# A change to a kernel

A Trainium2 kernel in raw Bass for eight cores. Each change is traced through the code before it is run; then its result is given, and at the end why.

## The inputs

From the reference program:

~~~python
D_MODEL = 1024
BATCH = 32
SEQ = 256
DEPTH = 2
DEC_BATCH = 8
DEC_SEQ = 2048
PAST_LEN = 512
GRID_W = 64
N_MIXERS = 2
N_CONV_LAYERS = (DEPTH + 1) // 2
N_ATTN_LAYERS = DEPTH // 2
HEAD_DIM = 128
N_HEADS = D_MODEL // HEAD_DIM
N_KV_HEADS = 2
QKV_DIM = (N_HEADS + 2 * N_KV_HEADS) * HEAD_DIM
D_FF = 2816
CONV_WIDTH = 3
Q_BLOCK = 128
ROPE_THETA = 10000.0
EPS = 1e-6
kernel_name = "hybrid_diffusion_conv_gqa_step"
def setup_inputs(seed: int = 0) -> dict:
    key = jax.random.key(seed)
    ks = jax.random.split(key, 24)
    def nrm(k, shape, scale):
        return jax.random.normal(k, shape, jnp.float32) * scale
    def gain(k, shape):
        return 1.0 + 0.05 * jax.random.normal(k, shape, jnp.float32)
    kv_shape_dec = (DEC_BATCH, N_ATTN_LAYERS, PAST_LEN, N_KV_HEADS, HEAD_DIM)
    return {
        'x_prompt': nrm(ks[0], (BATCH, SEQ, D_MODEL), 1.0),
        'x_sample': nrm(ks[1], (DEC_BATCH, DEC_SEQ, D_MODEL), 1.0),
        'cache_k': nrm(ks[2], kv_shape_dec, 1.0),
        'cache_v': nrm(ks[3], kv_shape_dec, 1.0),
        'c': nrm(ks[4], (DEC_BATCH, D_MODEL), 1.0),
        'c_ctx': nrm(ks[5], (D_MODEL,), 1.0),
        'mod_w': nrm(ks[6], (DEPTH, D_MODEL, 6 * D_MODEL), 0.5 * D_MODEL ** -0.5),
        'mod_b': nrm(ks[7], (DEPTH, 6 * D_MODEL), 0.02),
        'norm_mix_pre': gain(ks[8], (DEPTH, D_MODEL)),
        'norm_mix_post': gain(ks[9], (DEPTH, D_MODEL)),
        'norm_ffn_pre': gain(ks[10], (DEPTH, D_MODEL)),
        'norm_ffn_post': gain(ks[11], (DEPTH, D_MODEL)),
        'conv_w_in': nrm(ks[12], (N_CONV_LAYERS, D_MODEL, 3 * D_MODEL), D_MODEL ** -0.5),
        'conv_k': nrm(ks[13], (N_CONV_LAYERS, CONV_WIDTH, D_MODEL), 0.5),
        'conv_w_out': nrm(ks[14], (N_CONV_LAYERS, D_MODEL, D_MODEL), D_MODEL ** -0.5),
        'attn_w_qkv': nrm(ks[15], (N_ATTN_LAYERS, D_MODEL, QKV_DIM), D_MODEL ** -0.5),
        'attn_q_gain': gain(ks[16], (N_ATTN_LAYERS, HEAD_DIM)),
        'attn_k_gain': gain(ks[17], (N_ATTN_LAYERS, HEAD_DIM)),
        'attn_w_o': nrm(ks[18], (N_ATTN_LAYERS, N_HEADS * HEAD_DIM, D_MODEL), (N_HEADS * HEAD_DIM) ** -0.5),
        'ffn_w_up': nrm(ks[19], (DEPTH, D_MODEL, 2 * D_FF), D_MODEL ** -0.5),
        'ffn_conv': nrm(ks[20], (DEPTH, CONV_WIDTH, 2 * D_FF), 0.5),
        'ffn_w_down': nrm(ks[21], (DEPTH, D_FF, D_MODEL), D_FF ** -0.5),
    }
~~~

## The kernel

This version passes the check below. Parts that the changes do not touch are left out, as marked.

~~~python
import numpy as np
from contextlib import ExitStack
import concourse.bass as bass
import concourse.mybir as mybir
from concourse.bass_utils import run_bass_kernel_spmd
F32 = mybir.dt.float32
BF16 = mybir.dt.bfloat16
ALU = mybir.AluOpType
AF = mybir.ActivationFunctionType
D = 1024
KC = 8
DFF = 2816
NCF = 22
# ... lines 14 to 24 left out
P_QG = P_FCK + 264
# ... lines 26 to 28 left out
P_N = P_EPS + 1
# ... lines 30 to 34 left out
ROPE = "pe"
STAT = "dve"
STATN = "pe"
KEEP = 2
SCR = True
XD = ()
# ... lines 41 to 46 stand in the diff
SSQ = "act"
SPLIT = False
SPLIT2 = False
LATE = 60
EARLY = 40
def c_act(n, ptr=0):
    return 0.17 + n * 0.000833 + 0.09 * ptr
def c_dve(n):
    return 0.16 + n / 960.0
def c_dve2(n):
    return 0.13 + n / 1920.0
def c_pool(n):
    return 0.15 + n * 0.0022
def c_mm(count, n, passes=1):
    return count * max(n * passes / 2400.0 + 0.0025, 0.034)
class Tile:
    def __init__(self, pool, n, at=None):
        self.at = at
        self.pool = pool
        self.n = n
        self.slot = None
        self.ops = []
        self.todo = 0
class Slots:
    def __init__(self, name, count, reserve=0, psum=False, fifo=False):
        self.name = name
        self.count = count
        self.reserve = reserve
        self.psum = psum
        self.fifo = fifo
        self.owner = [None] * count
        self.queue = []
    def pick(self, n, when, need=0, at_=None):
        free = [o is None or o.todo == 0 for o in self.owner]
        best = None
        for s in range(0, self.count - n + 1, n):
            if not all(free[s:s + n]) or (at_ is not None and s not in at_):
                continue
# ... lines 85 to 91 left out
            key = (max(at + 0.13, when) if at else when, at > 0 and buddy, at)
# ... lines 93 to 104 left out
class Prog:
# ... lines 106 to 120 left out
        self.ops = []
    def op(self, e, fn, reads=(), writes=(), cost=0.3, table=None, dma=0, out=False):
        o = Op()
        o.e, o.fn, o.cost, o.table, o.dma, o.out = e, fn, cost, table, dma, out
        o.idx = o.prio = len(self.ops)
        deps = {}
        o.new = []
        o.tiles = []
        for key in list(reads) + list(writes):
            if isinstance(key, Tile):
                if key not in o.tiles:
                    o.tiles.append(key)
                    if not key.ops:
                        o.new.append(key)
                        key.pool.queue.append(key)
                    key.ops.append(o)
                    key.todo += 1
        for r in reads:
            w = self.lastw.get(r)
            if w is not None:
                deps[w.idx] = w
            if isinstance(r, Tile) and r.pool.psum:
                for x in self.readers.get(r, ()):
                    if x.e != e:
                        deps[x.idx] = x
        for k in writes:
            w = self.lastw.get(k)
            if w is not None:
                deps[w.idx] = w
            for x in self.readers.get(k, ()):
                deps[x.idx] = x
        for r in reads:
            self.readers.setdefault(r, []).append(o)
        for k in writes:
            self.lastw[k] = o
            self.readers[k] = []
        deps.pop(o.idx, None)
        o.deps = list(deps.values())
        o.users = []
        o.left = len(o.deps)
        for x in o.deps:
            x.users.append(o)
        o.ready = 0.0
        o.start = None
        self.ops.append(o)
        return o
    def dma(self, q, out, in_, nbytes, reads=(), writes=(), is_output=False):
        return self.op(q, lambda e: e.dma_start(out=out() if callable(out) else out, in_=in_() if callable(in_) else in_),
                       reads, writes, cost=0.55 if q == "pool" else 0.06, dma=nbytes, out=is_output)
    LAT = 0.13
    def schedule(self):
# ... lines 172 to 175 left out
        ops = self.ops
# ... lines 177 to 179 left out
        total = len(ops)
        while len(order) < total:
            while head < total and ops[head].start is not None:
                head += 1
            lim = min(total, head + self.WINDOW)
            while added < lim:
                o = ops[added]
                if o.left == 0:
                    cand[o.e].append(o)
                added += 1
            best = None
            for e, cs in cand.items():
                pick = None
                f = free[e]
                for o in cs:
                    st = o.ready if o.ready > f else f
                    ok = True
                    for t in o.new:
                        p = t.pool
                        if t.at is None and p.queue[0] is not t and (p.fifo or p.room() - t.n < p.reserve):
                            ok = False
                            break
                        got = p.pick(t.n, st, p.spare(t), t.at)
                        if got is None:
                            ok = False
                            break
                        if got[2] + self.LAT > st and got[2] > 0:
                            st = got[2] + self.LAT
                    if not ok:
                        continue
                    key = (st, o.prio)
                    if e == "act" and o.table is not None and o.table != table:
                        key = (st + 0.6, o.prio)
                    if pick is None or key < pick[0]:
                        pick = (key, o, st)
                if pick is not None and (best is None or pick[0] < best[0]):
                    best = pick
            if best is None:
                raise RuntimeError("schedule stuck at %d: %s" % (head, [(o.idx, o.e, [(t.pool.name, t.pool.room(), t.pool.queue[0] is t) for t in o.new]) for cs in cand.values() for o in cs][:12]))
            _, o, st = best
            e = o.e
            cand[e].remove(o)
            extra = []
            for t in o.new:
                _, s, _ = t.pool.pick(t.n, st, t.pool.spare(t), t.at)
                for i in range(s, s + t.n):
                    old = t.pool.owner[i]
                    if old is not None:
                        extra += old.ops
                    t.pool.owner[i] = t
                t.slot = s
                t.pool.queue.remove(t)
            if extra:
                last = {}
                for x in extra:
                    if x.dma:
                        last[x.idx] = x
                    elif x.e not in last or last[x.e].start < x.start:
                        last[x.e] = x
                o.deps = o.deps + list(last.values())
            for t in o.tiles:
                t.todo -= 1
            o.start = st
            cost = o.cost
            if e == "act" and o.table is not None and o.table != table:
                table = o.table
                cost += 1.3
            free[e] = st + cost
            if o.dma:
                b = max(st + cost + 0.8, dma_free)
# ... lines 250 to 265 left out
    def emit(self):
# ... lines 267 to 270 left out
        for o in self.order:
# ... lines 272 to 294 left out
            ins = o.fn(eng)
            if o.dma:
                ins.then_inc(self.sems[k], 16)
                cnt[k] += 16
                o.ev = (k, cnt[k])
            else:
                ins.then_inc(self.sems[e], 1)
# ... lines 302 to 304 left out
        have = waited["sp"]
        for o in self.order:
            if o.out:
                sk, v = o.ev
                if have.get(sk, 0) < v:
                    self.engs["sp"].wait_ge(self.sems[sk], v)
                    have[sk] = v
def run(gen):
    for _ in gen:
# ... lines 314 to 317 left out
    side = iter(side)
    credit = 0.0
    alive = True
    for _ in main:
# ... lines 322 to 330 left out
        for _ in side:
# ... lines 332 to 335 left out
def build_program():
    nc = bass.Bass("TRN2", target_bir_lowering=False)
    def din(name, shape):
        return nc.dram_tensor(name, list(shape), F32, kind="ExternalInput").ap()
    def dout(name, shape):
        return nc.dram_tensor(name, list(shape), F32, kind="ExternalOutput").ap()
# ... lines 342 to 346 left out
    wqk = din("wqk", [10, 128, KC * 128])
# ... lines 348 to 350 left out
    wdn = din("wdn", [2, 8, 128, NCF * 128])
# ... lines 352 to 354 left out
    rrot = din("rrot", [128, 128]) if ROPE != "dma" else None
    wds = nc.dram_tensor("wds", [2, 8, 128, NCF * 128], BF16, kind="Internal").ap() if SCR else None
# ... lines 357 to 359 left out
    with ExitStack() as es:
        P = Prog(nc, es)
        def sb(name, cols, dt):
            return es.enter_context(nc.sbuf_tensor(name, [128, cols], dt))
        NW, NEV, NFB, NSQ = 3, 8, 4, 4
# ... lines 365 to 367 left out
        w_t = sb("wsl", NW * 3072, BF16)
# ... lines 369 to 371 left out
        par_t = sb("par", P_N, F32)
        ones_t = sb("ones", 128, BF16)
        ones32_t = sb("ones32", 128, F32)
        id_t = sb("id", 128, BF16)
        rq_t = sb("rq", 17, F32)
        rrot_t = sb("rrotsb", 128, F32) if ROPE != "dma" else None
# ... lines 378 to 383 left out
        ax_t = sb("ax", NCF, BF16)
# ... lines 385 to 391 left out
        par = par_t[:]
        ones = ones_t[:]
# ... lines 394 to 397 left out
        PA = Slots("A", 6, reserve=1, psum=True)
        PB = Slots("B", 2, reserve=1, psum=True)
        W = Slots("W", 3 * NW, fifo=True)
        EV = Slots("EV", NEV, reserve=1)
        FB = Slots("FB", 2, reserve=1)
        TM = Slots("TM", 2, reserve=1)
        SQ = Slots("SQ", NSQ, reserve=1)
        def psv(t, c0=0, n=512):
            o = (t.slot + (6 if t.pool is PB else 0)) * 512 + c0
            return ps_t[:, o:o + n]
        def wv3(t, inner, nk=KC):
            return w_t[:, t.slot * 1024:t.slot * 1024 + nk * inner].rearrange("p (k n) -> p k n", n=inner)
        def evv(t, c0=0, n=512):
            return ev_t[:, t.slot * 512 + c0:t.slot * 512 + c0 + n]
        def fbv(t, c0=0, n=512):
            o = (t.slot + (2 if t.pool is TM else 0)) * 512 + c0
            return fb_t[:, o:o + n]
        def sqv(t, n=512):
            return sq_t[:, t.slot * 512:t.slot * 512 + n]
        def two(v):
# ... lines 418 to 426 stand in the diff
            return t
        def recast(l, after):
            for m in range(8):
                P.dma("pool", wds[l, m], wdn[l, m], NCF * 128 * 768, reads=after(m), writes=[("wds", l, m)])
        P.dma("sp", par, params, P_N * 512, writes=["par"])
        def load_x(ui, after=(), cts=(0, 1), q="sp"):
            for ct in cts:
                hb = 2 * ui + ct
                for kc in range(0, KC, XP):
                    P.dma(q, h[:, hb, kc:kc + XP, :], x_in[:, hb, kc:kc + XP, :], 262144 * XP,
                          reads=list(after), writes=[("h", k, hb) for k in range(kc, kc + XP)])
        load_x(0, cts=(0,) if START2 else (0, 1))
        P.op("dve", lambda e: e.memset(ones, 1.0), writes=["ones"])
        P.op("dve", lambda e: e.memset(ones32_t[:], 1.0), writes=["ones32"])
        P.op("act", lambda e: e.activation(out=silu_t[:], in_=par[:, P_CVEC:P_CVEC + 16], func=AF.Silu),
# ... lines 442 to 444 left out
        def mod_gen(l, parts, homes=()):
# ... lines 446 to 448 left out
            for part in parts:
                pt_ = Tile(PB, 1)
                for bi in range(4):
                    blk = part * 4 + bi
                    if homes:
                        c0 = homes.pop(0) * 1024
                        w3 = ra[:, c0:c0 + 2048].rearrange("p (k n) -> p k n", n=256)
# ... lines 456 to 458 left out
                    else:
                        wt = load_w(modw[l, blk], KC * 256)
                        wk = [wt]
                        wf = lambda wt=wt: wv3(wt, 256)
                    def f(e, wf=wf, pt_=pt_, bi=bi):
                        w3 = wf()
                        for j in range(2):
                            for kc in range(KC):
                                ins = e.matmul(psv(pt_, 4 * bi + 2 * j, 2), w3[:, kc, j * 128:(j + 1) * 128],
                                               silu_t[:, kc * 2:kc * 2 + 2], start=(kc == 0), stop=(kc == KC - 1))
                        return ins
# ... lines 470 to 481 left out
                if spec is not None:
                    ai, which, isA = spec
                    for v in range(2):
                        src = mv[:, part * 8:(part + 1) * 8, v]
# ... lines 486 to 514 left out
        def rstd(ss, dst, view, n, dim, extra=()):
            P.op("act", lambda e: e.activation(out=view(dst, 0, n), in_=psv(ss, 0, n), func=AF.Ln, bias=eps_ap, scale=1.0 / dim),
                 reads=[ss, "par"], writes=[dst], cost=c_act(n, 1), table="le")
            P.op("act", lambda e: e.activation(out=view(dst, 0, n), in_=view(dst, 0, n), func=AF.Exp, scale=-0.5),
                 reads=[dst], writes=[dst], cost=c_act(n), table="le")
        u_alt = a3[:, 8:16, :]
        def UK(ct, alt=False):
            if alt:
                return [("ra", 2 * (8 + kc) + ct) for kc in range(KC)]
            return [("u", kc, ct) for kc in range(KC)]
# ... lines 525 to 537 left out
        def norm_gen(U, l, ai, bpart, alt=False, first=False, split=False, by="pe", sq="act"):
            mv, cf = mvs[l], cfs[l]
            ud = u_alt if alt else u
            for ct in range(2):
# ... lines 542 to 560 left out
                for kc in range(KC):
# ... lines 562 to 566 left out
                    A, B = cf[:, ai, kc, U.v:U.v + 1], mv[:, bpart * 8 + kc, U.v:U.v + 1]
# ... lines 568 to 578 left out
        def norm_stats(U, out):
            for ct in range(2):
                ht = 2 * U.ui + ct
                ss = Tile(PB, 1)
# ... lines 583 to 593 left out
        def norm_apply(U, l, ai, bpart, rss, split=False):
            mv, cf = mvs[l], cfs[l]
            for ct in range(2):
                ht = 2 * U.ui + ct
                rs = rss[ct]
                for kc in range(KC):
# ... lines 600 to 602 left out
                    A, B = cf[:, ai, kc, U.v:U.v + 1], mv[:, bpart * 8 + kc, U.v:U.v + 1]
                    dst = u[:, kc, ct * 512:(ct + 1) * 512]
# ... lines 605 to 614 left out
        def proj_post_gen(U, l, gi, nk, wsrc, rhs_fn, rkeys, last=False, fix=False, ypos=None):
            cf = cfs[l]
            xt = Tile(PA, 1) if fix else None
# ... lines 618 to 642 left out
            for ci, ct in enumerate(U.cts):
                ss = Tile(PB, 1)
                ys = {}
                back = ci == 1 and nk > KC
                for mi, m in enumerate(reversed(range(KC)) if back else range(KC)):
                    if ci == 1 and m in kept:
                        wt = kept[m]
                    else:
                        wt = load_w(wsrc(m), nk * 128)
                        if nk == KC or m >= KC - KEEP:
                            kept[m] = wt
                    b = Tile(PA, 1)
                    cuts = [0, nk // 2, nk] if nk > 8 else [0, nk]
                    if ci == 0 and m < 3 and nk == 8 and gi == 1 and l == 0:
                        cuts = [0, 6, 8]
                    if ci == 0 and m < 3 and nk > 8:
                        cuts = [0, nk // 2, nk - 2, nk]
                    for k0, k1 in zip(cuts[:-1], cuts[1:]):
                        def f(e, k0=k0, k1=k1, b=b, wt=wt, ct=ct):
                            w3 = wv3(wt, 128, nk)
# ... lines 663 to 669 stand in the diff
                            w3 = wv3(wt, 128, nk)
# ... lines 671 to 677 stand in the diff
                        yv = lambda y=y: two(evv(y))
                        yk = [y]
                    elif pos[1] == 2:
                        c0 = pos[0] * 1024
                        v = ra[:, c0:c0 + 1024].bitcast(F32)
                        yv = lambda v=v: two(v)
# ... lines 684 to 703 left out
        def fix_column(l, gi, xt, last):
            cf = cfs[l]
            P.op("act", lambda e: e.activation(out=sx_t[:], in_=psv(xt, 0, 8), func=AF.Square), reads=[xt], writes=["sx"], cost=0.2)
            P.op("dve", lambda e: e.tensor_tensor(out=hx_t[:, 0:8], in0=psv(xt, 0, 8), in1=cf[:, gi, :, 0], op=ALU.mult),
                 reads=[xt, ("coef", l, gi, 0)], writes=["hx"], cost=0.17)
            sx = Tile(PB, 1)
            def f(e):
                for m in range(KC):
                    ins = e.matmul(psv(sx, 0, 1), ones, sx_t[:, m:m + 1], start=(m == 0), stop=(m == KC - 1))
                return ins
            P.op("pe", f, reads=["sx", "ones"], writes=[sx], cost=c_mm(8, 1))
            P.op("act", lambda e: e.activation(out=hx_t[:, 8:9], in_=psv(sx, 0, 1), func=AF.Ln, bias=eps_ap, scale=1.0 / D),
                 reads=[sx, "par"], writes=["hr"], cost=0.27, table="le")
            P.op("act", lambda e: e.activation(out=hx_t[:, 8:9], in_=hx_t[:, 8:9], func=AF.Exp, scale=-0.5),
                 reads=["hr"], writes=["hr"], cost=0.2, table="le")
            hk = [("h", m, 1) for m in range(KC)]
            P.op("dve", lambda e: e.scalar_tensor_tensor(out=h[:, 1, :, 511], in0=hx_t[:, 0:8], scalar=hx_t[:, 8:9], in1=h[:, 1, :, 511],
                                                         op0=ALU.mult, op1=ALU.add), reads=["hx", "hr"] + hk, writes=hk, cost=0.17)
# ... lines 722 to 737 stand in the diff
            q = lambda: fbv(t, 128, 2 * nch).rearrange("p (j c) -> p j c", j=2)
            kb = lambda j: kj(j).unsqueeze(1).broadcast_to([128, 2, nch])
            rk, qk = ("fr", id(t)), ("fq", id(t))
            P.op("dve", lambda e: e.tensor_tensor(out=r(), in0=src[:, 0:2, :], in1=kb(0), op=ALU.mult),
                 reads=[t, spat, "par"], writes=[rk], cost=0.25)
            for j in (1, 2):
                P.op("dve", lambda e, j=j: e.tensor_tensor(out=q(), in0=src[:, j:j + 2, :], in1=kb(j), op=ALU.mult),
                     reads=[t, spat, "par"], writes=[qk], cost=0.25)
                P.op("dve", lambda e: e.tensor_tensor(out=r(), in0=r(), in1=q(), op=ALU.add),
                     reads=[t, rk, qk], writes=[rk], cost=0.25)
            return t, r, rk
        def conv_in_gen(U, alt, pre={}):
            ck = lambda j, i: par[:, P_CK + j * 8 + i:P_CK + j * 8 + i + 1]
            for i in range(8):
                wt = pre[i] if i in pre else load_w(win[i], KC * 384)
# ... lines 753 to 759 stand in the diff
                mm_pair(Tx, wt, 384, 256, alt)
                P.op("dve", lambda e, Tx=Tx, csb=csb: e.tensor_tensor(out=evv(csb, 0, 1024), in0=evv(csb, 0, 1024), in1=psv(Tx, 0, 1024), op=ALU.mult),
                     reads=[Tx, csb], writes=[csb], cost=c_dve(1024))
                Tb = Tile(PA, 2)
                mm_pair(Tb, wt, 384, 0, alt)
                P.op("act", lambda e, i=i, csb=csb, rc=rc: e.activation(out=evv(rc, 0, 1024), in_=evv(csb, 0, 1024), func=AF.Copy, scale=ck(1, i)),
                     reads=[csb, "par"], writes=[rc], cost=c_act(1024, 1))
                for j, d in ((0, -1), (2, 1)):
                    def f(e, i=i, csb=csb, rc=rc, j=j, d=d):
                        src, _ = taps(evv(csb, 0, 1024), U, d)
                        _, dst = taps(evv(rc, 0, 1024), U, d)
                        return e.scalar_tensor_tensor(out=dst, in0=src, scalar=ck(j, i), in1=dst, op0=ALU.mult, op1=ALU.add)
                    P.op("dve", f, reads=[csb, rc, "par"], writes=[rc], cost=c_dve(1024))
                P.op("dve", lambda e, i=i, rc=rc, Tb=Tb: e.tensor_tensor(out=a3[:, i, :], in0=evv(rc, 0, 1024), in1=psv(Tb, 0, 1024), op=ALU.mult),
                     reads=[rc, Tb], writes=G(i * 1024, (i + 1) * 1024), cost=c_dve(1024))
# ... lines 775 to 782 left out
            if U is S1:
                allk = [("cb", o, i) for o in (0, 2) for i in range(8)]
                P.op("dve", lambda e: e.tensor_copy(out=hx_t[:, 10:11], in_=cb[:, 0, 0:1]), reads=allk, writes=["cball"], cost=0.1)
                t, r, rk = boundary(8, lambda j: par[:, P_CK + j * 8:P_CK + j * 8 + 8], cb, "cball", None)
                P.op("dve", lambda e: e.tensor_tensor(out=ax_t[:, 0:8], in0=r()[:, 0, :], in1=bb[:, 0, :], op=ALU.mult),
                     reads=[t, rk], writes=["ax"], cost=0.16)
                P.op("dve", lambda e: e.tensor_tensor(out=a3[:, 0:8, 0], in0=r()[:, 1, :], in1=bb[:, 1, :], op=ALU.mult),
                     reads=[t, rk], writes=[k for i in range(8) for k in G(i * 1024, i * 1024 + 512)], cost=0.16)
        def AK(k, ct):
            return G(k * 1024 + ct * 512, k * 1024 + (ct + 1) * 512)
        def rhs_a(k, ct):
            return a3[:, k, ct * 512:(ct + 1) * 512]
        def conv_out_gen(U):
            return proj_post_gen(U, 0, 1, KC, lambda m: wout[m], rhs_a, AK, fix={"S0": None, "S1": True}.get(U.name, False), ypos=YP[("conv", U.name)])
        def ffn_in_gen(U, l):
            fck = lambda j, s, c: par[:, P_FCK + l * 132 + j * 44 + s * 22 + c: P_FCK + l * 132 + j * 44 + s * 22 + c + 1]
            for c in range(NCF):
                wt = load_w(wup[l, c], KC * 256)
# ... lines 801 to 807 stand in the diff
                         reads=[T, "par"], writes=[ev], cost=c_act(1024, 1))
                    if U.sample:
                        c0, o = (1022, 0) if U is S0 else (0, 2)
                        P.op("act", lambda e, T=T, s=s, c=c, c0=c0, o=o: e.activation(out=zb[:, o:o + 2, s * 22 + c], in_=psv(T, c0, 2), func=AF.Copy),
                             reads=[T], writes=[("zb", o, s * 22 + c)], cost=0.2)
                    for j, d in ((0, -1), (2, 1)):
                        def f(e, ev=ev, T=T, s=s, c=c, j=j, d=d):
                            src, _ = taps(psv(T, 0, 1024), U, d)
                            _, dst = taps(evv(ev, 0, 1024), U, d)
                            return e.scalar_tensor_tensor(out=dst, in0=src, scalar=fck(j, s, c), in1=dst, op0=ALU.mult, op1=ALU.add)
                        P.op("dve", f, reads=[T, ev, "par"], writes=[ev], cost=c_dve(1024))
                    if s == 0:
                        P.op("act", lambda e, ev=ev: e.activation(out=evv(ev, 0, 1024), in_=evv(ev, 0, 1024), func=AF.Silu),
                             reads=[ev], writes=[ev], cost=c_act(1024), table="silu")
                P.op(MUL if c < NCF - 2 else "dve", lambda e, c=c, g=evs[0], p_=evs[1]: e.tensor_tensor(out=a3[:, c, :], in0=evv(g, 0, 1024), in1=evv(p_, 0, 1024), op=ALU.mult),
                     reads=evs, writes=G(c * 1024, (c + 1) * 1024), cost=c_dve(1024) if MUL == "dve" else c_pool(1024))
                yield
            if U is S1:
                allk = [("zb", o, i) for o in (0, 2) for i in range(44)]
                P.op("dve", lambda e: e.tensor_copy(out=hx_t[:, 10:11], in_=zb[:, 0, 0:1]), reads=allk, writes=["zball"], cost=0.1)
                t, r, rk = boundary(44, lambda j: par[:, P_FCK + l * 132 + j * 44:P_FCK + l * 132 + (j + 1) * 44], zb, "zball", None)
                P.op("act", lambda e: e.activation(out=r()[:, :, 0:22], in_=r()[:, :, 0:22], func=AF.Silu),
                     reads=[t, rk], writes=[rk], cost=0.25, table="silu")
                P.op("dve", lambda e: e.tensor_tensor(out=ax_t[:, 0:22], in0=r()[:, 0, 0:22], in1=r()[:, 0, 22:44], op=ALU.mult),
                     reads=[t, rk], writes=["ax"], cost=0.16)
# ... lines 833 to 839 stand in the diff
        YP = {("conv", "S0"): full(range(8, 16)), ("conv", "P"): full(range(8, 16)),
              ("conv", "S1"): full(range(16, 22)) + half([4, 6]),
              ("wo", "S1"): [None] * 6 + half([4, 6]),
              ("wo", "S0"): [None] + full(range(15, 22)),
              ("wo", "P"): full(range(14, 22))}
        for l_ in range(2):
# ... lines 846 to 848 left out
        qb = a3[:, 0:8, :]
# ... lines 850 to 855 left out
        tab = ra[:, TB0:TB0 + 4096].bitcast(F32).rearrange("p (a t) -> p a t", a=2)
# ... lines 857 to 862 left out
        TK = G(TB0, TB0 + 4096)
        att_scale = float(128 ** -0.5)
        qg = par[:, P_QG:P_QG + 1]
# ... lines 866 to 871 left out
        def qk_gen(U, wt, hd, ct):
            kbase = (PAST + U.h0) if U.sample else 0
            if hd >= 8:
                j = hd - 8
                dst = kt[:, j, kbase + ct * 512:kbase + (ct + 1) * 512]
                dk = KK(j, kbase + ct * 512, 512)
                so = None if U.sample else k_out[:, j, ct * 512:(ct + 1) * 512]
                gain = kg
            else:
                dst = qb[:, hd, ct * 512:(ct + 1) * 512]
                dk = AK(hd, ct)
# ... lines 883 to 885 left out
            def f(e):
                w3 = wv3(wt, 128)
                for kc in range(KC):
                    ins = e.matmul(psv(b), w3[:, kc, :], u[:, kc, ct * 512:(ct + 1) * 512], start=(kc == 0), stop=(kc == KC - 1))
                return ins
# ... lines 891 to 893 left out
            ss = Tile(PB, 1)
            P.op("pe", lambda e: e.matmul(psv(ss), ones, sqv(s), start=True, stop=True), reads=[s, "ones"], writes=[ss], cost=c_mm(1, 512))
            X = Tile(EV, 1)
# ... lines 897 to 901 left out
            Y = Tile(EV, 1)
            P.op("dve", lambda e: e.scalar_tensor_tensor(out=evv(Y), in0=psv(b), scalar=gain, in1=evv(X), op0=ALU.mult, op1=ALU.mult),
                 reads=[b, X, "par"], writes=[Y], cost=c_dve(512))
            if so is not None:
                P.op("act", lambda e: e.activation(out=dst, in_=evv(Y), func=AF.Copy), reads=[Y], writes=dk, cost=c_act(512))
                P.dma("sp", so, lambda: evv(Y), 262144, reads=[Y], is_output=True)
                return
            if ROPE == "dma":
                Z = Tile((FB, TM)[ct], 1)
                zv = lambda: fbv(Z)
                zk = [("z", id(Z), i) for i in range(4)]
                for i in range(4):
                    d0 = 32 * (i ^ 1)
                    P.dma("sp", lambda d0=d0: zv()[d0:d0 + 32, :], lambda i=i: evv(Y)[32 * i:32 * i + 32, :], 65536, reads=[Y, Z], writes=[zk[i]])
            else:
                zv = lambda: psv(b)
                zk = []
# ... lines 919 to 927 stand in the diff
                vch = (4 + U.h0 // 128 + tt) if U.sample else tt
                b = Tile(PA, 1)
                def f(e, b=b, tt=tt):
                    w3 = wv3(wt, 256)
                    for kc in range(KC):
                        ins = e.matmul(psv(b, 0, 256), u[:, kc, tt * 128:(tt + 1) * 128], w3[:, kc, :], start=(kc == 0), stop=(kc == KC - 1))
                    return ins
                P.op("pe", f, reads=[wt] + UK(tt // 4), writes=[b], cost=c_mm(8, 256))
                P.op("act", lambda e, b=b, vch=vch: e.activation(out=v2(vch), in_=psv(b, 0, 256).rearrange("p (a n) -> p a n", a=2), func=AF.Copy),
                     reads=[b], writes=VK(vch, 1), cost=c_act(256))
                if not U.sample:
                    t = Tile(EV, 1)
                    P.op("act", lambda e, b=b, t=t: e.activation(out=evv(t, 0, 256), in_=psv(b, 0, 256), func=AF.Copy),
                         reads=[b], writes=[t], cost=c_act(256))
                    P.dma("sp", v_out[tt * 128:(tt + 1) * 128, :], lambda t=t: evv(t, 0, 256), 131072, reads=[t], is_output=True)
                yield
        def attn_in_gen(U, kv, q):
            if U.sample:
                for a in range(2):
                    P.dma("sp", tab[:, a, :], rope[a, :, U.h0:U.h0 + 1024], 524288, writes=G(TB0 + a * 2048, TB0 + (a + 1) * 2048))
            if kv and KVCT:
                wt = load_w(wv, KC * 256)
                wk = [load_w(wqk[hd], KC * 128) for hd in (8, 9)]
                for ct in range(2):
                    yield from v_gen(U, ct, wt)
                    for x in range(2):
                        qk_gen(U, wk[x], 8 + x, ct)
# ... lines 955 to 961 stand in the diff
                    yield
        def make_identity():
            t = Tile(PB, 1)
            P.op("pe", lambda e: e.matmul(psv(t, 0, 128), rrot_t[:], rrot_t[:], start=True, stop=True), reads=["rrot"], writes=[t], cost=0.2)
            P.op("act", lambda e: e.activation(out=id_t[:], in_=psv(t, 0, 128), func=AF.Copy), reads=[t], writes=["id"], cost=0.3)
            P.op("dve", lambda e: e.memset(rq_t[:, 16:17], float(np.exp(att_scale))), writes=["base"])
        def attend_gen(U):
            if U.sample:
                yield from attend_sample(U)
            else:
                yield from attend_prompt(U)
        def exp_op(pt, sb_, on):
            ptv = lambda lo=0, n=1024: evv(pt, 0, 512).bitcast(BF16)[:, lo:lo + n]
# ... lines 975 to 977 left out
            else:
                raw = Tile(EV, 2)
                P.op("dve", lambda e: e.tensor_copy(out=evv(raw, 0, 1024), in_=psv(sb_, 0, 1024)), reads=[sb_], writes=[raw], cost=c_dve(1024))
                P.op("pool", lambda e: e.tensor_tensor(out=ptv(), in0=rq_t[:, 16:17].broadcast_to([128, 1024]), in1=evv(raw, 0, 1024), op=ALU.pow),
                     reads=[raw, "base"], writes=[pt], cost=c_pool(1024))
            return ptv
# ... lines 984 to 989 stand in the diff
                j = hd // 4
                o0 = 128 * j
                vof = 1 if j else 0
                dof = 0 if j else 128
                qk = AK(hd, 0) + AK(hd, 1)
                OA = Tile(PA, 2, (4,))
                OB = Tile(PB, 1)
                par_ = hd % 2
# ... lines 998 to 1004 stand in the diff
                        for h_ in range(2):
                            ins = e.matmul(psv(sb_, h_ * 512), kt[:, j, k0:k0 + 128], qb[:, hd, h_ * 512:(h_ + 1) * 512], start=True, stop=True)
                        return ins
                    o = P.op("pe", sc, reads=KK(j, k0, 128) + qk, writes=[sb_], cost=c_mm(2, 512))
                    o.prio -= EARLY
                    ptv = exp_op(pt, sb_, "dve" if x in XD else "act")
                    def pv(e, gs, x=x, vch=vch, ptv=ptv, ob=ob, o0=o0):
                        for g in gs:
                            ins = e.matmul(ob(g), ptv(g * 128, 128), vb[:, vch, o0:o0 + 129], start=(x == 0 and g % 3 == 0), stop=(x == 19 and (g % 3 == 2 or g == 7)))
                        return ins
                    if x in XD:
                        wait_.append((x + XL, pv, pt, vch))
                    else:
                        pvs(pv, pt, vch, OA, OB)
                    while wait_ and wait_[0][0] <= x:
# ... lines 1020 to 1028 stand in the diff
                    ot = OA if b < 2 else OB
                    bank = lambda b=b, n=n, ot=ot: psv(ot, (b % 2) * 512 if b < 2 else 0, n * 129).rearrange("p (g n) -> p g n", n=129)
                    rv = rq_t[:, par_ * 8 + b * 3:par_ * 8 + b * 3 + n]
                    rk = ("rq", par_, b)
                    ok = ("ov", id(O), b)
                    P.op("dve", lambda e, bank=bank, rv=rv, dof=dof: e.reciprocal(out=rv, in_=bank()[:, :, dof]), reads=[ot], writes=[rk], cost=0.2)
                    P.op("dve", lambda e, bank=bank, rv=rv, vof=vof, b=b, n=n, ov=ov: e.tensor_tensor(
                        out=ov(b * 384, n * 128).rearrange("p (g n) -> p g n", n=128), in0=bank()[:, :, vof:vof + 128],
                        in1=rv.unsqueeze(2).broadcast_to([128, n, 128]), op=ALU.mult),
                        reads=[ot, rk, O], writes=[ok], cost=c_dve(n * 128))
                    def tr(e, b=b, n=n, ov=ov, tv=tv):
                        for g in range(3 * b, 3 * b + n):
                            ins = e.transpose(tv(g * 128, 128), ov(g * 128, 128), id_t[:])
                        return ins
# ... lines 1043 to 1045 left out
        def attend_prompt(U):
            for sq in range(4):
                for hp in range(4):
                    hd, j, q0 = hp * 2, hp // 2, sq * 256
# ... lines 1050 to 1056 left out
                    def sc(e, sb_=sb_, sq=sq, j=j, q_ap=q_ap, pair=pair):
                        for x in range(2):
                            k0 = sq * 256 + x * 128
                            ins = e.matmul(pair(psv(sb_, x * 512)), kt[:, j, k0:k0 + 128], q_ap, start=True, stop=True)
# ... lines 1061 to 1064 left out
                    def pv(e, ptv=ptv, sq=sq, ob=ob, j=j):
                        for x in range(2):
                            ins = e.matmul(psv(ob), vb[:, 2 * sq + x, j * 129:j * 129 + 128], ptv(x * 512, 512), start=(x == 0), stop=(x == 1))
                        return ins
                    P.op("pe", pv, reads=[pt] + VK(2 * sq, 2), writes=[ob], cost=c_mm(2, 512))
                    def g(e, ptv=ptv, db=db):
                        for x in range(2):
                            ins = e.matmul(psv(db), ones, ptv(x * 512, 512), start=(x == 0), stop=(x == 1))
# ... lines 1073 to 1087 left out
        run(norm_gen(S0, 0, 0, 0, alt=True, first=True))
# ... lines 1089 to 1100 left out
        run(weave(loading(conv_in_gen(S1, False), 2), chain(norm_gen(PU, 0, 0, 0, alt=True), mod_gen(0, [3], HM)), 3.3))
# ... lines 1102 to 1104 left out
        for U, nxt, side in ((S0, lambda: norm_gen(S1, 0, 2, 3, by=STATN), [5]), (S1, lambda: norm_gen(PU, 0, 2, 3, by=STATN), [0, 1, 2]),
                             (PU, lambda: norm_gen(S0, 1, 0, 0, by=STATN, split=SPLIT2), [3, 4, 5])):
# ... lines 1107 to 1123 left out
        for i, _ in enumerate(attend_gen(S1)):
# ... lines 1125 to 1134 left out
        for U, nxt in ((S0, lambda: norm_gen(S1, 1, 2, 3, by=STATN)), (S1, lambda: norm_gen(PU, 1, 2, 3, by=STATN)), (PU, None)):
# ... lines 1136 to 1164 left out
    wdn = inp["ffn_w_down"]
# ... lines 1166 to 1183 left out
    R = np.zeros((128, 128), np.float32)
# ... lines 1185 to 1193 left out
    par = np.zeros((128, P_N), np.float32)
# ... lines 1195 to 1246 left out
~~~

## The check

Each version is built for the chip and then run in the instruction-level simulator with its race detector on. The run must end, and the outputs must be finite and agree with the reference within bounds. A version can fail by a data race, a semaphore race, a deadlock, NaN or inf, wrong values, a read of memory that it has not written, or a refusal by the build. The simulator fills memory that was never written with NaN and refuses most reads of bytes that still belong to an earlier tile.

## Change 1, to the kernel above

~~~diff
--- before.py
+++ after.py
@@ -41,6 +41,12 @@
 XP = 4
 KVCT = True
 ST1 = False
+RPS = False
+WH = True
+FP = 1
+QIN = False
+TINS = False
+QPRE = 2
 XL = 5
 PVG = ((0, 1, 2, 3, 4, 5), (6, 7))
 SBY = "pe"
@@ -418,9 +424,20 @@
             return v.rearrange("p (x t) -> p x t", x=2)
         def G(lo, hi):
             return [("ra", g) for g in range(lo // 512, (hi - 1) // 512 + 1)]
+        held = []
+        def wkeys(t, nk, k0, k1):
+            if t in held:
+                return [t] + [("wh", id(t), x) for x in range(2) if k0 < (x + 1) * nk // 2 and k1 > x * nk // 2]
+            return [t]
         def load_w(src, ncols):
             t = Tile(W, (ncols + 1023) // 1024)
-            if isinstance(src, tuple):
+            if isinstance(src, tuple) and len(src) == 3:
+                hc = ncols // 2
+                for x in range(2):
+                    P.dma("sp", lambda x=x: w_t[:, t.slot * 1024 + x * hc:t.slot * 1024 + (x + 1) * hc], src[0][:, x * hc:(x + 1) * hc], hc * 256,
+                          reads=[src[1], t], writes=[("wh", id(t), x)])
+                held.append(t)
+            elif isinstance(src, tuple):
                 P.dma("sp", lambda: w_t[:, t.slot * 1024:t.slot * 1024 + ncols], src[0], ncols * 256, reads=[src[1]], writes=[t])
             else:
                 P.dma("pool", lambda: w_t[:, t.slot * 1024:t.slot * 1024 + ncols], src, ncols * 512, writes=[t])
@@ -663,7 +680,7 @@
                             for k in range(k0, k1):
                                 ins = e.matmul(psv(b), w3[:, k, :], rhs_fn(k, ct), start=(k == 0), stop=(k == nk - 1))
                             return ins
-                        P.op("pe", f, reads=[wt] + [key for k in range(k0, k1) for key in rkeys(k, ct)], writes=[b],
+                        P.op("pe", f, reads=wkeys(wt, nk, k0, k1) + [key for k in range(k0, k1) for key in rkeys(k, ct)], writes=[b],
                              cost=c_mm(k1 - k0, 512))
                     if fix and ct == 0:
                         def fx(e, m=m, wt=wt):
@@ -671,7 +688,7 @@
                             for k in range(nk):
                                 ins = e.matmul(psv(xt, m, 1), w3[:, k, :], ax_t[:, k:k + 1], start=(k == 0), stop=(k == nk - 1))
                             return ins
-                        P.op("pe", fx, reads=[wt, "ax"], writes=[xt], cost=c_mm(nk, 1))
+                        P.op("pe", fx, reads=wkeys(wt, nk, 0, nk) + ["ax"], writes=[xt], cost=c_mm(nk, 1))
                     pos = ypos[m] if (ci == 1 and ypos) else None
                     if pos is None:
                         y = Tile(EV, 1)
@@ -722,16 +739,17 @@
             if last:
                 for m in range(KC):
                     P.dma("sp", h_out[:, 1, m, :], h[:, 1, m, :], 262144, reads=[hk[m]], is_output=True)
-        def mm_pair(T, wt, inner, lo, alt=False):
+        def mm_pair(T, wt, inner, lo, alt=False, parts=1):
             ud = u_alt if alt else u
-            for ct in range(2):
-                def f(e, ct=ct):
+            st = KC // parts
+            for ct, k0 in [(ct, k0) for ct in range(2) for k0 in range(0, KC, st)]:
+                def f(e, ct=ct, k0=k0):
                     w3 = wv3(wt, inner)
-                    for kc in range(KC):
+                    for kc in range(k0, k0 + st):
                         ins = e.matmul(psv(T, ct * 512, 512), w3[:, kc, lo:lo + 128], ud[:, kc, ct * 512:(ct + 1) * 512],
                                        start=(kc == 0), stop=(kc == KC - 1))
                     return ins
-                P.op("pe", f, reads=[wt] + UK(ct, alt), writes=[T], cost=c_mm(8, 512))
+                P.op("pe", f, reads=[wt] + UK(ct, alt)[k0:k0 + st], writes=[T], cost=c_mm(st, 512))
         def boundary(nch, kj, src, spat, after):
             t = Tile(TM, 1)
             r = lambda: fbv(t, 0, 2 * nch).rearrange("p (j c) -> p j c", j=2)
@@ -753,7 +771,7 @@
                 csb = Tile(EV, 2)
                 rc = Tile(EV, 2)
                 Tc = Tile(PA, 2)
-                mm_pair(Tc, wt, 384, 128, alt)
+                mm_pair(Tc, wt, 384, 128, alt, FP if i == 0 else 1)
                 P.op("act", lambda e, Tc=Tc, csb=csb: e.activation(out=evv(csb, 0, 1024), in_=psv(Tc, 0, 1024), func=AF.Copy),
                      reads=[Tc], writes=[csb], cost=c_act(1024))
                 Tx = Tile(PA, 2)
@@ -801,7 +819,7 @@
                 evs = []
                 for s in range(2):
                     T = Tile(PA, 2)
-                    mm_pair(T, wt, 256, s * 128)
+                    mm_pair(T, wt, 256, s * 128, False, FP if c == 0 else 1)
                     ev = Tile(EV, 2)
                     evs.append(ev)
                     P.op("act", lambda e, ev=ev, T=T, s=s, c=c: e.activation(out=evv(ev, 0, 1024), in_=psv(T, 0, 1024), func=AF.Copy, scale=fck(1, s, c)),
@@ -833,7 +851,7 @@
                 P.op("dve", lambda e: e.tensor_tensor(out=a3[:, :, 0], in0=r()[:, 1, 0:22], in1=r()[:, 1, 22:44], op=ALU.mult),
                      reads=[t, rk], writes=[k for i in range(NCF) for k in G(i * 1024, i * 1024 + 512)], cost=0.16)
         def ffn_out_gen(U, l):
-            return proj_post_gen(U, l, 3, NCF, (lambda m: (wds[l, m], ("wds", l, m))) if SCR else (lambda m: wdn[l, m]), rhs_a, AK, last=(l == 1),
+            return proj_post_gen(U, l, 3, NCF, (lambda m: (wds[l, m], ("wds", l, m)) + ((0,) if WH else ())) if SCR else (lambda m: wdn[l, m]), rhs_a, AK, last=(l == 1),
                                  fix={"S0": None, "S1": True}.get(U.name, False), ypos=YP[("ffn%d" % l, U.name)])
         full = lambda cs: [(c, 2) for c in cs]
         half = lambda cs: [(c, 1) for c in cs]
@@ -919,9 +937,14 @@
                 P.op("pe", lambda e: e.matmul(psv(b), rrot_t[:], evv(Y), start=True, stop=True), reads=[Y, "rrot"], writes=[b], cost=c_mm(1, 512, 2))
             P.op(COS, lambda e: e.tensor_tensor(out=evv(X), in0=evv(Y), in1=tab[:, 0, ct * 512:(ct + 1) * 512], op=ALU.mult),
                  reads=[Y] + TK, writes=[X], cost=c_dve(512) if COS == "dve" else c_pool(512))
-            P.op("dve", lambda e: e.tensor_tensor(out=evv(Y), in0=zv(), in1=tab[:, 1, ct * 512:(ct + 1) * 512], op=ALU.mult),
-                 reads=[Z] + zk + TK if zk else [b] + TK, writes=[Y], cost=c_dve(512))
-            P.op("dve", lambda e: e.tensor_tensor(out=dst, in0=evv(Y), in1=evv(X), op=ALU.add), reads=[Y, X], writes=dk, cost=c_dve(512))
+            if RPS:
+                P.op("dve", lambda e: e.tensor_tensor(out=psv(b), in0=psv(b), in1=tab[:, 1, ct * 512:(ct + 1) * 512], op=ALU.mult),
+                     reads=[b] + TK, writes=[b], cost=c_dve(512))
+                P.op("dve", lambda e: e.tensor_tensor(out=dst, in0=psv(b), in1=evv(X), op=ALU.add), reads=[b, X], writes=dk, cost=c_dve(512))
+            else:
+                P.op("dve", lambda e: e.tensor_tensor(out=evv(Y), in0=zv(), in1=tab[:, 1, ct * 512:(ct + 1) * 512], op=ALU.mult),
+                     reads=[Z] + zk + TK if zk else [b] + TK, writes=[Y], cost=c_dve(512))
+                P.op("dve", lambda e: e.tensor_tensor(out=dst, in0=evv(Y), in1=evv(X), op=ALU.add), reads=[Y, X], writes=dk, cost=c_dve(512))
         def v_gen(U, half=None, wt=None):
             wt = wt or load_w(wv, KC * 256)
             for tt in (range(8) if half is None else range(4 * half, 4 * half + 4)):
@@ -955,7 +978,7 @@
                         yield
             elif kv:
                 yield from v_gen(U)
-            for hd in ([8, 9] if kv and not KVCT else []) + (list(range(8)) if q else []):
+            for hd in ([8, 9] if kv and not KVCT else []) + (list(range(QPRE if QIN and U.sample else 8)) if q else []):
                 wt = load_w(wqk[hd], KC * 128)
                 for ct in range(2):
                     qk_gen(U, wt, hd, ct)
@@ -984,6 +1007,40 @@
         def pvs(pv, pt, vch, OA, OB):
             for gs in PVG:
                 P.op("pe", lambda e, gs=gs: pv(e, gs), reads=[pt] + VK(vch, 1), writes=([OA] if gs[0] < 6 else []) + ([OB] if gs[-1] > 5 else []), cost=c_mm(len(gs), 129))
+        def q_late(U, hd):
+            wt = load_w(wqk[hd], KC * 128)
+            for ct in range(2):
+                dst = qb[:, hd, ct * 512:(ct + 1) * 512]
+                dk = AK(hd, ct)
+                b = Tile(PB, 1)
+                for k0 in range(0, KC, 4):
+                    def f(e, b=b, ct=ct, k0=k0):
+                        w3 = wv3(wt, 128)
+                        for kc in range(k0, k0 + 4):
+                            ins = e.matmul(psv(b), w3[:, kc, :], u[:, kc, ct * 512:(ct + 1) * 512], start=(kc == 0), stop=(kc == KC - 1))
+                        return ins
+                    P.op("pe", f, reads=[wt] + UK(ct), writes=[b] + dk, cost=c_mm(4, 512))
+                    yield
+                s = Tile(SQ, 1)
+                P.op("dve", lambda e, s=s, b=b: e.tensor_tensor(out=sqv(s), in0=psv(b), in1=psv(b), op=ALU.mult), reads=[b], writes=[s], cost=c_dve(512))
+                Y = Tile(EV, 1)
+                P.op("dve", lambda e, Y=Y, b=b: e.tensor_scalar(out=evv(Y), in0=psv(b), scalar1=qg, scalar2=None, op0=ALU.mult), reads=[b, "par"], writes=[Y], cost=c_dve(512))
+                yield
+                ss = Tile(PB, 1)
+                P.op("pe", lambda e, s=s, ss=ss: e.matmul(psv(ss), ones, sqv(s), start=True, stop=True), reads=[s, "ones"], writes=[ss], cost=c_mm(1, 512))
+                R = Tile(FB, 1)
+                rstd(ss, R, fbv, 512, 128)
+                C = Tile(TM, 1)
+                P.op("pool", lambda e, C=C, Y=Y, ct=ct: e.tensor_tensor(out=fbv(C), in0=evv(Y), in1=tab[:, 0, ct * 512:(ct + 1) * 512], op=ALU.mult),
+                     reads=[Y] + TK, writes=[C], cost=c_pool(512))
+                yield
+                r = Tile(PB, 1)
+                P.op("pe", lambda e, r=r, Y=Y: e.matmul(psv(r), rrot_t[:], evv(Y), start=True, stop=True), reads=[Y, "rrot"], writes=[r], cost=c_mm(1, 512, 2))
+                P.op("dve", lambda e, r=r, ct=ct: e.tensor_tensor(out=psv(r), in0=psv(r), in1=tab[:, 1, ct * 512:(ct + 1) * 512], op=ALU.mult),
+                     reads=[r] + TK, writes=[r], cost=c_dve(512))
+                P.op("dve", lambda e, r=r, C=C: e.tensor_tensor(out=psv(r), in0=psv(r), in1=fbv(C), op=ALU.add), reads=[r, C], writes=[r], cost=c_dve(512))
+                P.op("dve", lambda e, r=r, R=R, dst=dst: e.tensor_tensor(out=dst, in0=psv(r), in1=fbv(R), op=ALU.mult), reads=[r, R], writes=dk, cost=c_dve(512))
+                yield
         def attend_sample(U):
             order = [(c * 128, c) for c in range(20)]
             for hd in range(8):
@@ -998,7 +1055,10 @@
                 def ob(g, a=OA, b=OB):
                     return (psv(a, (g // 3) * 512 + (g % 3) * 129, 129) if g < 6 else psv(b, (g % 3) * 129, 129))
                 wait_ = []
+                side = q_late(U, hd + QPRE) if QIN and hd + QPRE < 8 else iter(())
                 for x, (k0, vch) in enumerate(order):
+                    if x % 2 == 1:
+                        next(side, None)
                     sb_ = Tile(PA, 2, (0, 2) if U.sample else None)
                     pt = Tile(EV, 1)
                     def sc(e, sb_=sb_, k0=k0, j=j, hd=hd):
@@ -1020,9 +1080,11 @@
                         _, pv_, pt_, vch_ = wait_.pop(0)
                         pvs(pv_, pt_, vch_, OA, OB)
                     yield
+                for _ in side:
+                    pass
                 O = Tile(EV, 1)
                 ov = lambda lo, n, O=O: evv(O, 0, 512).bitcast(BF16)[:, lo:lo + n]
-                T = Tile(PB, 1)
+                T = Tile(PA, 2, (0, 2)) if QIN and TINS else Tile(PB, 1)
                 tv = lambda lo, n, T=T: psv(T).bitcast(BF16)[:, lo:lo + n]
                 for b in range(3):
                     n = 3 if b < 2 else 2
~~~

### Trace

1. Hunks in order.
 - Constants: `RPS=False`, `WH=True`, `FP=1`, `QIN=False`, `TINS=False`, `QPRE=2`.
 - `load_w`: a 3-tuple source now gives two SP DMAs into one W tile, under keys `("wh", id(t), x)`; `held` and `wkeys` are new.
 - `proj_post_gen`: its two PE ops read through `wkeys`.
 - `mm_pair`: split by `parts`; two callers pass `FP`.
 - `ffn_out_gen`: adds a third tuple element while `WH` holds.
 - Rope tail: a PSUM form under `RPS`.
 - `attn_in_gen`: head range under `QIN`.
 - `q_late` is added, `attend_sample` steps `side`, and T may move to PA.

2. Which hunks act? With `FP=1`, `st=8`; the pair list is (0,0),(1,0), kc runs 0..7, `UK(ct, alt)[0:8]` is the whole list and the cost is c_mm(8,512). `RPS=False` takes the old two rope ops. `QIN=False` gives range(8) and `side = iter(())`, so `next(side, None)` yields nothing and T stays `Tile(PB, 1)`. Those hunks leave the program as it was. Only the W-tile path acts.

3. Do the halves cover the weights? `SCR=True`, so `ffn_out_gen` gives `(wds[l, m], ("wds", l, m), 0)`, of length 3. ncols = 22*128 = 2816 and hc = 1408 = 11*128. The DMAs write columns 0..1407 and 1408..2815 of a three-slot (3072-column) region. Both sides are bf16, so each half moves 1408*2*128 bytes = hc*256. Size and bounds hold.

4. Does each matmul wait for its half? `wkeys` with nk=22: cut (0,11) meets x=0 only, since 11 > 11 is false; (11,22) meets x=1; (11,20) and (20,22) meet x=1. `fx` covers 0..22 and names both. `self.lastw` of each `wh` key is its DMA, so the read after write is ordered. `held` keeps each tile alive, so `id(t)` cannot be reused and membership is by identity. This side is ordered.

5. Who orders the two DMAs against the slot's previous tenant? The old load had `writes=[t]` in one op, which was also the op that took the slot. The new ops have `reads=[src[1], t], writes=[("wh", id(t), x)]`. In `op`, DMA x=0 finds `not key.ops`, so `o.new=[t]` and t is queued in W. DMA x=1 finds `key.ops` non-empty, so its `o.new` is empty.

6. What dependencies does x=1 get? For reads, `self.lastw.get(t)` is None because nobody writes t now. The reader branch applies only to PSUM pools, and W is not one. Its write key is fresh. Only the recast DMA that writes `("wds", l, m)` remains. So x=1 does not depend on x=0, and `left` counts the recast alone.

7. Can the scheduler take x=1 before x=0? For x=0 the loop over `o.new` applies: W is fifo, so `p.queue[0] is not t` makes it not ok, or `pick` returns None while the three-slot group's owner has `todo` left, or `st` is raised to `got[2] + LAT`. For x=1 that loop is empty, so ok is True and `st = max(o.ready, f)`. The choice is the smallest (st, prio); prio breaks ties only. Whenever the slot is busy, or was released later than the SP engine is free, x=1 wins. Does anything check that `t.slot` is set? The printed placing loop `for t in o.new` is skipped, and the address lambda runs at emit, when t.slot has since been filled in. The build thus has no printed complaint.

8. Trips by hand. W has 3*NW = 9 slots, which holds three 3-slot weight tiles. Take m=0,1,2 of an FFN output projection as resident. Load m=3 must reuse the group of one of them, say slot 0. While m=0's PE matmuls are unscheduled its `todo` is above 0, so x=0 of m=3 is refused. If `wds[l,3]` is already recast, x=1 of m=3 is ready and is placed on SP at once. Later m=0's ops finish, x=0 of m=3 is picked, and `extra += old.ops` is added to x=0's deps only. At emit the stream on SP has x=1 of m=3 first, writing columns 1408..2815 of slots 0..2, with a wait for the recast and nothing for m=0's matmuls of k=11..21, which read exactly those bytes. A middle trip, m=5, has the same shape. The last ones, m=6 and 7, are kept for ct=1 (`m >= KC - KEEP`), so their regions are read even longer.

9. Could another wait cover it? A wait attached to x=0 of m=3 comes later in SP's stream, and waits of earlier x=0 loads cover only older tenants. The reader is on PE, the writer is a DMA. Per the Trainium skill's page on DMA, the only ordering a kernel author has is a completion semaphore waited on before issue; the shared queue gives none. Two early x=1 DMAs whose tiles later land in the same group would likewise be unordered writes. Lines 106 to 120 hide WINDOW, so how far ahead loads are seen is not shown. A short window narrows the case, yet the comparison of st in step 7 favours x=1 even after the owner's ops are placed.

10. Does a similar pattern elsewhere close it? The O tile in `attend_sample` is also only read by its three `tensor_tensor` ops and the PE transposes after them, with `ok` keys written. That tile needs one of eight EV slots and its three `tensor_tensor` ops share DVE. Each can be placed as soon as a slot is free, so it does not show that a full three-group fifo pool is safe. For the W halves the pool is the prefetch limiter, so the blocked state is usual.

11. Other failure kinds. A deadlock has no new cycle, because the scheduler places an op only once the ops it waits for have been placed. Wrong values would follow from the same overwrite, but the race detector meets the unordered DMA write against the PE read first. The hidden scheduler and emitter lines are the remaining doubt. The forecast is a data race on `w_t` in the FFN output projections.

Verdict before the run: it fails with a data race (chance of passing: 12 in 100).

### Result

The version failed with a data race.

~~~text
RaceCondition: Single-core race (core 0)
WRITE(wsl) without proper synchronization with prior op READ(wsl) which is PE instruction #2321, but this WRITE is only synchronized with PE instructions through #2271. The current op is SDMA packets on HWDGE queue of SP (qSPDynamicHW) engines 0,1,2,3,4,5,6,7,8,9,10,11,12,13,14,15 (#38 on engine 0).
Prior Instruction I-4141 :  PE Matmult out=[dt.float32@ps_set+1536:[[4096, 128], [1, 512]]] in=[dt.bfloat16@u_set+7680:[[8192, 128], [1, 512]], dt.bfloat16@wsl_set+7936:[[9216, 128], [1, 128]]] start_tensor_calc=False stop_tensor_calc=True tile_size=(128, 128) tile_position=(0, 0)  update:S[s_pe]++1
Current Instruction I-4187 :  SP DMACopy out=[dt.bfloat16@wsl_set+7552:[[9216, 128], [1, 1408]]] in=[dt.bfloat16@wds_set+1408:[[2816, 128], [1, 1408]]] queue=qSPDynamicHW mode=Copy oob_is_err=True cce_op=AluOpType.bypass single_packet=False ant_dge_precooked=True  update:S[d_sp6]+=16
~~~

## Trying a fix

Steps 5 to 8 found it. Write offset 7552 is 6144 + 1408, the x=1 half in slots 6 to 8; PE #2321 reads 7936, a `wup` tile's k=7, yet SP is synchronized only through #2271. The half must follow its tile's slot takeover on SP.

~~~diff
--- before.py
+++ after.py
@@ -200,5 +200,5 @@
                 for o in cs:
                     st = o.ready if o.ready > f else f
-                    ok = True
+                    ok = all(t in o.new or t.slot is not None for t in o.tiles)
                     for t in o.new:
                         p = t.pool
~~~

Both halves are issued by SP, so once x=1 can be placed only after x=0 has set `t.slot`, it follows the waits of x=0 in SP's stream, and the halves still need no wait on each other. No space is added. Schedules shift, also for the O tile, but the earliest unplaced op never lacks a slot through the new test. The remaining risk lies in the left-out emit and semaphore lines. Chance of passing: 88 in 100.

The patched version passed the check.

The run confirms that the slot test in `schedule` removes the reported race and leaves none that the check finds; the patched version was not run on a chip. It cures the fault. The second half gives up only overtaking the first, and the O tile's later ops are held too, untested alone. Under `QIN`, still False, `q_late` squares with `in0=psv(b), in1=psv(b)`, two PSUM inputs, which needs mending.

## Why change 1 failed

The deciding rule is in the code: only the op with the tile in its `o.new` goes through `pick` and receives `extra += old.ops`. Before the change one load op per weight tile did both. With both halves on SP, placing the second after the first puts the first's waits ahead of it. A chip is exposed too: by the Trainium skill's DMA page a DMA engine waits on no semaphore, and any wait is done by the issuing sequencer before dispatch. Without SP's wait for PE's matmuls the weights could be overwritten before PE reads them (not run).

The trace in hindsight. Steps 5 to 7 decided it: `o.new` is empty for the second half. The result settles step 9's doubt about how far ahead loads are seen, for this load. The old reader was an FFN-in weight tile and the writer layer 0's m=0; step 8's m=3 against m=0 was only an illustration.

Step 7 is false in "Whenever the slot is busy, or was released later than the SP engine is free, x=1 wins": the busy case holds once x=1 is ready, but for a released slot both halves start from the later of `o.ready` and `f`, and x=0, once it passes the queue test, loses only if the release time plus `LAT` exceeds that.

Step 10 is false in "Each can be placed as soon as a slot is free": only the op holding O in `o.new` is gated. Its "only read by" also rests on left-out lines. The patched version's slot test covers that tile too.

Step 9 goes too far in "the shared queue gives none": within one ring a later packet's write does come after an earlier packet's read, though two writes are not ordered there. The rule it cites is about two DMAs; what is missing here is SP's wait for PE's matmuls, which no DMA queue supplies.

To carry over. When one load of a pooled tile is split into several ops, check that every part, and not only the op that first names the tile, is held until the slot is assigned and is ordered after the old tenant's last uses, by its own waits or by following the first part on the same issuing engine.
